# A change to a kernel

A Trainium2 kernel in raw Bass. Each change is traced through the code before it is run; then its result is given, and at the end why.

## The inputs

From the reference program:

~~~python
D_MODEL = 1024
BATCH = 1
SEQ = 512
DEPTH = 1
CHUNK = 64
N_META = 16
PAD_FRONT = (-N_META) % CHUNK
CONV_DIM = D_MODEL
CONV_WIDTH = 31
M_HEADS = 4
M_DV = D_MODEL // M_HEADS
M_DK = M_DV // 2
M_DIM = M_HEADS * M_DV
QK_SCALE = M_DK ** -0.5
N_EXPERTS = 32
TOP_K = 4
D_FF = D_MODEL
SWIGLU_ALPHA = 1.702
SWIGLU_LIMIT = 7.0
MOE_BLOCK = 128
NORM_EPS = 1e-5
NEG_GATE = -1.0e4
GLU_OFF = 0
Q_OFF = GLU_OFF + 2 * CONV_DIM
K_OFF = Q_OFF + M_HEADS * M_DK
V_OFF = K_OFF + M_HEADS * M_DK
I_OFF = V_OFF + M_DIM
F_OFF = I_OFF + M_HEADS
O_OFF = F_OFF + M_HEADS
GC_OFF = O_OFF + M_DIM
GM_OFF = GC_OFF + D_MODEL
N_IN = GM_OFF + D_MODEL
kernel_name = 'hybrid_conformer_mlstm_moe_block'
_drawn_inputs = setup_inputs
def setup_inputs(seed: int = 0) -> dict:
    key = jax.random.key(seed)
    ks = jax.random.split(key, 24)
    D = D_MODEL
    nrm = jax.random.normal
    b_in = 0.02 * nrm(ks[4], (DEPTH, N_IN), jnp.float32)
    b_in = b_in.at[:, F_OFF:O_OFF].add(jnp.linspace(3.0, 6.0, M_HEADS))
    return {
        'x': nrm(ks[0], (BATCH, SEQ, D), jnp.float32),
        'meta_tokens': nrm(ks[1], (N_META, D), jnp.float32),
        'norm_mix_g': 1.0 + 0.02 * nrm(ks[2], (DEPTH, D), jnp.float32),
        'w_in': nrm(ks[3], (DEPTH, D, N_IN), jnp.float32) * D ** -0.5,
        'b_in': b_in,
        'conv_dw_w': nrm(ks[5], (DEPTH, CONV_WIDTH, CONV_DIM), jnp.float32) * CONV_WIDTH ** -0.5,
        'conv_dw_b': 0.02 * nrm(ks[6], (DEPTH, CONV_DIM), jnp.float32),
        'conv_ln_g': 1.0 + 0.02 * nrm(ks[7], (DEPTH, CONV_DIM), jnp.float32),
        'conv_ln_b': 0.02 * nrm(ks[8], (DEPTH, CONV_DIM), jnp.float32),
        'conv_pw_w': nrm(ks[9], (DEPTH, CONV_DIM, D), jnp.float32) * CONV_DIM ** -0.5,
        'conv_pw_b': 0.02 * nrm(ks[10], (DEPTH, D), jnp.float32),
        'mlstm_norm_g': 1.0 + 0.02 * nrm(ks[11], (DEPTH, M_DIM), jnp.float32),
        'mlstm_out_w': nrm(ks[12], (DEPTH, M_DIM, D), jnp.float32) * M_DIM ** -0.5,
        'w_out': nrm(ks[13], (DEPTH, D, D), jnp.float32) * D ** -0.5,
        'norm_ffn_g': 1.0 + 0.02 * nrm(ks[14], (DEPTH, D), jnp.float32),
        'router_w': nrm(ks[15], (DEPTH, D, N_EXPERTS), jnp.float32) * D ** -0.5,
        'router_b': 0.01 * nrm(ks[16], (DEPTH, N_EXPERTS), jnp.float32),
        'expert_w1': nrm(ks[17], (DEPTH, N_EXPERTS, D, 2 * D_FF), jnp.float32) * D ** -0.5,
        'expert_b1': 0.02 * nrm(ks[18], (DEPTH, N_EXPERTS, 2 * D_FF), jnp.float32),
        'expert_w2': nrm(ks[19], (DEPTH, N_EXPERTS, D_FF, D), jnp.float32) * D_FF ** -0.5,
        'expert_b2': 0.02 * nrm(ks[20], (DEPTH, N_EXPERTS, D), jnp.float32),
        'final_norm_g': 1.0 + 0.02 * nrm(ks[21], (D,), jnp.float32),
    }
def setup_inputs(seed=0):
    import zlib
    import numpy as np
    out = dict(_drawn_inputs(seed))
    spreads = {}
    factors = {'expert_b1': 5.495, 'expert_b2': 6.268, 'final_norm_g': 2.746}
    for name, (base, spread) in spreads.items():
        noise = np.random.default_rng([zlib.crc32(name.encode()), seed]).standard_normal(out[name].shape)
        drawn = base * np.exp(spread * noise) if base else spread * noise
        out[name] = jnp.asarray(drawn.astype(out[name].dtype))
    for name, factor in factors.items():
        out[name] = (out[name] * factor).astype(out[name].dtype)
    return out
~~~

## The kernel

This version passes the check below. Parts that the changes do not touch are left out, as marked.

~~~python
import concourse.bass as bass
from concourse import mybir
from contextlib import ExitStack
import numpy as np
F32 = mybir.dt.float32
F32R = mybir.dt.float32r
BF16 = mybir.dt.bfloat16
I32 = mybir.dt.int32
U32 = mybir.dt.uint32
ACT = mybir.ActivationFunctionType
ALU = mybir.AluOpType
AX = mybir.AxisListType
P = 128
D = 1024
# ... lines 15 to 19 left out
TT = SEQ // P
# ... lines 21 to 32 left out
NE = 32
# ... lines 34 to 60 left out
PARTS = 3
# ... lines 62 to 72 left out
def hybrid_block(nc, x, meta_tokens, norm_mix_g, w_in, b_in, conv_dw_w, conv_dw_b, conv_ln_g, conv_ln_b,
# ... lines 74 to 76 left out
    with ctx:
        def sem(name):
            return ctx.enter_context(nc.semaphore(name))
# ... lines 80 to 191 left out
        earlier = in_stage("earlier", [P, P], BF16)
# ... lines 193 to 212 left out
        u2T = in_stage("u2T", [P, 2, KT, P])
        bias_rest = in_stage("bias_rest", [PARTS * NE, 3 * D])
        bias_parts = in_stage("bias_parts", [PARTS * NE, 3 * D], BF16)
        expert_row = in_stage("expert_row", [PARTS * NE, NE + 1], BF16)
        row_pick = in_stage("row_pick", [PARTS * NE, 32], BF16)
        assert ffn_at[0] <= gates_at + chan
        y_in = at("y_in", [P, TT, TOPK, D], F32, ring_end - TT * TOPK * size([P, D]))
        u2_dram = nc.dram_tensor("u2_rows", [SEQ, D], F32).ap()
        y_dram = nc.dram_tensor("y_rows", [SEQ * TOPK * CG, GRP], F32).ap()
        table = nc.dram_tensor("slot_table", [PASSES * SLOTS * NE, 1], I32).ap()
        square_sum = small[:, 0:5]
        row_rstd = small[:, 5:10]
        minus_half = small[:, 10:11]
        if_bias = small[:, 11:12]
        m_prev = small[0:HEADS, 12:17]
        minus_m_end = small[0:HEADS, 17:22]
        den_inv = small[:, 22:26]
        head_square = small[:, 26:30]
        head_rstd = small[:, 30:34]
        head_scale = small[:, 34:38]
        q_bias = small[:, 38:42]
        h_square = small[:, 42:46]
        h_rstd = small[:, 46:50]
        f_square = small[:, 50:54]
        f_rstd = small[:, 54:58]
        ln_rstd = small[:, 58:62]
        banks = ctx.enter_context(nc.psum_tensor("banks", [P, 8, 512], F32)).ap()
        x_in = [sem(f"x_in{i}") for i in range(TT)]
        meta_in, g_in, vecs_in, ifw_in, vb_in = sem("meta_in"), sem("g_in"), sem("vecs_in"), sem("ifw_in"), sem("vb_in")
        consts_made, ifw_zeroed = sem("consts_made"), sem("ifw_zeroed")
        squared, rstd_made, scaled = sem("squared"), sem("rstd_made"), sem("scaled")
        u_transposed, u_hi_made, u_lo_made = sem("u_transposed"), sem("u_hi_made"), sem("u_lo_made")
        vecs_transposed, vecs_made = sem("vecs_transposed"), sem("vecs_made")
        ifw_hi_made, ifw_lo_made, if_mm, if_rows = sem("ifw_hi_made"), sem("ifw_lo_made"), sem("if_mm"), sem("if_rows")
        w_in_sem = [sem("w_loaded0"), sem("w_loaded1")]
        w_hi_made = [sem("w_hi_made0"), sem("w_hi_made1")]
        w_lo_made = [sem("w_lo_made0"), sem("w_lo_made1")]
        mm_done = sem("mm_done")
        glu_sig = sem("glu_sig")
        glu_out = sem("glu_out")
        qk_out, v_out = sem("qk_out"), sem("v_out")
        sig_out = sem("sig_out")
        conv_step, dve_step, act_step, pool_step = sem("conv_step"), sem("dve_step"), sem("act_step"), sem("pool_step")
        abs_f, softplus, m_rows, gate_rows_made = sem("abs_f"), sem("softplus"), sem("m_rows"), sem("gate_rows_made")
        ln_mm, centered, squares_made, summed_up, var_made, rstd_bc_made = sem("ln_mm"), sem("centered"), sem("squares_made"), sem("summed_up"), sem("var_made"), sem("rstd_bc_made")
        normed, silu_made, silu_hi_made, silu_lo_made = sem("normed"), sem("silu_made"), sem("silu_hi_made"), sem("silu_lo_made")
        cols_mm, cols_made = sem("cols_mm"), sem("cols_made")
        head_mm, e_made, d_made, head_out = sem("head_mm"), sem("e_made"), sem("d_made"), sem("head_out")
        kt_mm, kw_made, outer_mm, state_out = sem("kt_mm"), sem("kw_made"), sem("outer_mm"), sem("state_out")
        h_mm, den_made, h_squared, h_scaled, tok_made = sem("h_mm"), sem("den_made"), sem("h_squared"), sem("h_scaled"), sem("tok_made")
        ht_mm, ht_gated, h_hi_made, h_lo_made, og_made = sem("ht_mm"), sem("ht_gated"), sem("h_hi_made"), sem("h_lo_made"), sem("og_made")
        pw_out, ow_out, mixed, mix_hi_made, mix_lo_made = sem("pw_out"), sem("ow_out"), sem("mixed"), sem("mix_hi_made"), sem("mix_lo_made")
        res_in, wo_out = sem("res_in"), sem("wo_out")
        stored = sem("stored")
        gf_in, router_in, u2_made, u2_stored = sem("gf_in"), sem("router_in"), sem("u2_made"), [sem(f"u2_stored{i}") for i in range(TT)]
        u2_mm, u2T_made, logits_mm, place_mm = sem("u2_mm"), sem("u2T_made"), sem("logits_mm"), sem("place_mm")
        moe_consts, mask_made, dest_made, table_set, table_written = sem("moe_consts"), sem("mask_made"), sem("dest_made"), sem("table_set"), sem("table_written")
        table_in, tables_made, passes_made, shifted, gate_exp = sem("table_in"), sem("tables_made"), sem("passes_made"), sem("shifted"), sem("gate_exp")
# ... lines 271 to 277 stand in the diff
        bias_in, bias_mm, bias_made = sem("bias_in"), sem("bias_mm"), sem("bias_made")
        y_loaded = [sem(f"y_loaded{i}") for i in range(TT + 1)]
        last_g_in, summed, out_made = sem("last_g_in"), sem("summed"), sem("out_made")
        PAIR_TICKS = 8
        def pair_tick(n, k):
            return n * PAIR_TICKS + (PAIR_TICKS + k)
        def w_source(stage_pair, s, j):
            m, a0, b0, step = {
                QK_PAIR: (w_in[0], Q_OFF, K_OFF, GRP),
                V_PAIR: (w_in[0], V_OFF, V_OFF + GRP, 2 * GRP),
                PW_PAIR: (conv_pw_w[0], 0, GRP, 2 * GRP),
                OW_PAIR: (mlstm_out_w[0], 0, GRP, 2 * GRP),
                WO_PAIR: (w_out[0], 0, GRP, 2 * GRP),
            }[stage_pair]
            return m.rearrange("(k p) n -> p k n", p=P)[:, :, bass.ds(j * step + (b0 if s else a0), GRP)]
        def slot_of(unit):
            return (unit + (unit >= GATES_AFTER)) % 3
        def w_loads(n):
            return 32 * min(n + 1, QK_PAIR) + 16 * max(n + 1 - QK_PAIR, 0)
        SIG_OFFS = (GC_OFF, O_OFF, GM_OFF)
        IDX = 3 + TG
        last_part = slice(NE * (PARTS - 1), NE * PARTS)
        block = ctx.enter_context(nc.Block())
        @block.sync
        def _(sp):
            def load_pair(n, source, first=False):
                for s in range(2):
                    if not first:
                        sp.wait_ge(w_lo_made[s], n)
                    sp.dma_start(stage[:, s], source(s)).then_inc(w_in_sem[s], 16)
            def load_glu(n, first=False):
                for s in range(2):
                    if not first:
                        sp.wait_ge(w_lo_made[s], n)
                    for part, off in enumerate((0, GATE_OFF)):
                        cols = win[:, :, bass.ds(n * GRP + (off + P * s), P)]
                        sp.dma_start(stage[:, s, :, P * part:P * (part + 1)], cols).then_inc(w_in_sem[s], 16)
            win = w_in[0].rearrange("(k p) n -> p k n", p=P)
            xt = x[0].rearrange("(i p) d -> i p d", p=P)
            for i in range(TT):
                sp.dma_start(x_sb[:, i], xt[i]).then_inc(x_in[i], 16)
            sp.dma_start(meta_sb, meta_tokens).then_inc(meta_in, 16)
            load_glu(0, first=True)
            b2 = b_in[0]
            rows = [(B_A, b2[0:V_OFF], V_OFF // P), (B_SIG, b2[GC_OFF:GC_OFF + D], KT), (B_SIG + KT, b2[O_OFF:O_OFF + D], KT),
                    (B_SIG + 2 * KT, b2[GM_OFF:GM_OFF + D], KT), (LN_G, conv_ln_g[0], KT), (LN_B, conv_ln_b[0], KT),
                    (PW_B, conv_pw_b[0], KT), (MN_G, mlstm_norm_g[0], KT), (DW_B, conv_dw_b[0], KT)]
            for r, src, n in rows:
                sp.dma_start(vec_rows[r:r + n], src.rearrange("(r c) -> r c", c=P)).then_inc(vecs_in, 16)
            sp.dma_start(tap_rows, conv_dw_w[0]).then_inc(vecs_in, 16)
            with nc.allow_non_contiguous_dma(reason="8 biases"):
                for r, off in ((0, I_OFF), (F_ROW, F_OFF)):
                    sp.dma_start(if_bias[r:r + HEADS], b2[off:off + HEADS].rearrange("(r c) -> r c", c=1)).then_inc(vecs_in, 16)
            sp.dma_start(vb_bc, b_in[:, V_OFF:V_OFF + D].to_broadcast([P, D])).then_inc(vb_in, 16)
            with sp.Fori(1, 4) as j:
                load_glu(j)
            for stage_pair in (QK_PAIR, V_PAIR):
                for j in range(2):
# ... lines 336 to 373 left out
            for m in range(PARTS):
                sp.dma_start(bias_rest[NE * m:NE * (m + 1), 0:2 * D], expert_b1[0]).then_inc(bias_in, 16)
                sp.dma_start(bias_rest[NE * m:NE * (m + 1), 2 * D:3 * D], expert_b2[0]).then_inc(bias_in, 16)
# ... lines 377 to 408 left out
        def _(pool):
# ... lines 410 to 444 left out
            for s in range(2):
                pool.wait_ge(w_hi_made[s], 1)
                nc.gpsimd.tensor_tensor(w_lo[:, s], stage[:, s], w_hi[:, s].bitcast(F32), ALU.subtract).then_inc(w_lo_made[s], 1)
            pool.wait_ge(ifw_hi_made, 1)
            nc.gpsimd.tensor_tensor(wif_lo, wif, wif_hi.bitcast(F32), ALU.subtract).then_inc(ifw_lo_made, 1)
            def split_pair(n):
                for s in range(2):
                    pool.wait_ge(w_hi_made[s], n + 1)
                    pool.wait_ge(mm_done, pair_tick(n, 8 if s else 2) - PAIR_TICKS)
                    nc.gpsimd.tensor_tensor(w_lo[:, s], stage[:, s], w_hi[:, s].bitcast(F32),
                                            ALU.subtract).then_inc(w_lo_made[s], 1)
# ... lines 456 to 495 left out
            for m in range(PARTS):
# ... lines 497 to 521 left out
            with pool.Fori(0, passes) as q:
                with pool.Fori(0, NE) as e:
                    n = q * NE + e
                    nc.gpsimd.tensor_copy(row_now, row_of[:, :, bass.ds(n, 1)].rearrange("p t o -> p (t o)")).then_inc(idx_step, 1)
                    pool.wait_ge(xs_used, n + 2)
# ... lines 527 to 546 left out
        def _(act):
# ... lines 548 to 661 left out
                head_exp(j)
            act.wait_ge(summed_up, 2)
            sigmoid_pair(4)
            for k in range(KT):
                act.wait_ge(normed, k + 1)
                nc.scalar.activation(conv[:, k], conv[:, k], ACT.Silu, scale=vec[:, LN_G + k:LN_G + k + 1],
                                     bias=vec[:, LN_B + k:LN_B + k + 1]).then_inc(silu_made, 1)
            sigmoid_pair(5)
            def scaled_keys(c):
                n = P if c else META
                act.wait_ge(kt_mm, c + 1)
                act.wait_ge(outer_mm, HEADS * c)
                for h in range(HEADS):
                    nc.scalar.activation(kw_sb[0:n, h], banks[0:n, 1, P * h:P * (h + 1)], ACT.Copy,
                                         scale=cols[0:n, c, W_ROW + h:W_ROW + h + 1]).then_inc(kw_made, 1)
            scaled_keys(0)
            for i in range(TT):
                act.wait_ge(den_made, i + 1)
                act.wait_ge(ht_mm, 2 * i)
                for h in range(HEADS):
                    nc.scalar.activation(h_tok[:, h], banks[:, 4 + h, 0:DV], ACT.Square, scale=den_inv[:, h:h + 1],
                                         accum_out=head_square[:, h:h + 1]).then_inc(h_squared, 1)
                if i + 1 < TT:
                    scaled_keys(i + 1)
                act.wait_ge(h_scaled, i + 1)
                act.wait_ge(h_squared, HEADS * (i + 1))
                for h in range(HEADS):
                    nc.scalar.activation(h_tok[:, h], banks[:, 4 + h, 0:DV], ACT.Copy,
                                         scale=head_scale[:, h:h + 1]).then_inc(tok_made, 1)
                for f in range(2):
                    act.wait_ge(ht_gated, 2 * i + f + 1)
                    nc.scalar.activation(h_hi[:, 4 * f:4 * f + 4, P * i:P * (i + 1)],
                                         gates[:, OG + 4 * f:OG + 4 * f + 4, P * i:P * (i + 1)], ACT.Copy).then_inc(h_hi_made, 1)
                act.wait_ge(silu_made, KT)
                act.wait_ge(mm_done, pair_tick(SIG_PAIR + 5, 8))
                for k in SILU_TILES[i]:
                    nc.scalar.activation(silu_hi[:, k], conv[:, k], ACT.Copy).then_inc(silu_hi_made, 1)
            for n in range(PW_PAIR, OW_PAIR + 1):
                for s in range(2):
                    split_hi(n + 1, s)
            for n in range(KT):
                if n == 4:
                    split_hi(WO_PAIR, 0)
                act.wait_ge(mixed, n + 1)
                nc.scalar.activation(mix_hi[:, n], gates[:, GC + n], ACT.Copy).then_inc(mix_hi_made, 1)
            split_hi(WO_PAIR, 1)
            for s in range(2):
                split_hi(WO_PAIR + 1, s)
            for s in range(2):
                act.wait_ge(w_lo_made[s], WO_PAIR + 2)
            for i in range(TT):
                act.wait_ge(wo_out, TT + i + 1)
                nc.scalar.activation(u2[:, i], h_res[:, i], ACT.Square, accum_out=h_square[:, i:i + 1]).then_inc(squared, 1)
                if i:
                    u2T_part(act, i - 1)
            u2T_part(act, TT - 1)
            act.wait_ge(bias_in, 16 * 2 * PARTS)
            nc.scalar.activation(bias_parts, bias_rest, ACT.Copy).then_inc(bias_split, 1)
# ... lines 720 to 731 stand in the diff
            def pick_rows(e):
                nc.scalar.activation(row_pick, expert_row[:, bass.ds(e, 1)].to_broadcast([PARTS * NE, 32]), ACT.Copy).then_inc(bias_made, 1)
            act.wait_ge(moe_consts, 3)
            pick_rows(0)
            act.wait_ge(passes_made, 1)
            passes = act.value_load(n_passes[0:1, 0:1], min_val=1, max_val=PASSES)
            with act.Fori(0, passes) as q:
                with act.Fori(0, NE) as e:
                    n = q * NE + e
                    act.wait_ge(bias_mm, n * 2 + 1)
                    nc.scalar.activation(bias1, banks[:, 3].rearrange("p (h n) -> p h n", h=2), ACT.Copy).then_inc(bias_made, 1)
                    act.wait_ge(bias_mm, n * 2 + 2)
                    nc.scalar.activation(bias2, banks[:, 4, 0:GRP], ACT.Copy).then_inc(bias_made, 1)
                    pick_rows(e + 1)
                    def sigmoid(t):
                        act.wait_ge(glu_made, n * TG + (t + 1))
                        nc.scalar.activation(sig[:, t], hid[:, t, 0:GRP], ACT.Sigmoid, scale=ALPHA).then_inc(sig_made, 1)
                    for t in range(TG):
                        sigmoid(t)
                    act.wait_ge(xs_used, n + 2)
                    for m in range(2):
                        nc.scalar.activation(xT[:, 4 * m:4 * m + 4], banks[:, m, 0:4 * SLOTS].rearrange("p (k s) -> p k s", s=SLOTS),
                                             ACT.Copy).then_inc(xT_made, 1)
            for i in range(TT):
                act.wait_ge(summed, i + 1)
                nc.scalar.activation(y_in[:, i, 0], h_res[:, i], ACT.Square, accum_out=f_square[:, i:i + 1]).then_inc(squared, 1)
        @block.tensor
        def _(pe):
            def product(dst, stationary, moving, k):
                a, b = stationary
                c, d = moving
                for n, (l, r) in enumerate(((a, c), (b, c), (a, d))):
                    last = nc.tensor.matmul(dst, l, r, start=(k == 0 and n == 0), stop=(k == KT - 1 and n == 2))
                return last
            def weights(s, k, c):
                return w_hi[:, s, k, P * c:P * (c + 1)], w_lo[:, s, k, P * c:P * (c + 1)]
            def channel_tile(s, c, src, dst, span, ticks=None):
                hi, lo = src
                for k in range(KT):
                    last = product(dst, weights(s, k, c), (hi[:, k, span], lo[:, k, span]), k)
                if ticks:
                    last.then_inc(mm_done, ticks)
            u = (u_hi, u_lo)
            halves = [slice(HALF * h, HALF * (h + 1)) for h in range(2)]
            main = slice(META, NT)
            pe.wait_ge(consts_made, 1)
            for j in range(2 * TT + 1):
                i, h = j // 2, j % 2
                pe.wait_ge(scaled, i + 1)
                if j >= 6:
                    pe.wait_ge(u_lo_made, j - 5)
                if i < TT:
                    for k in range(4):
                        col = P * (4 * h + k)
                        last = nc.tensor.transpose(banks[:, j % 6, P * k:P * (k + 1)], x_sb[:, i, col:col + P], ident)
                else:
                    for k in range(KT):
                        last = nc.tensor.transpose(banks[:, j % 6, META * k:META * (k + 1)], meta_sb[:, P * k:P * (k + 1)],
# ... lines 790 to 958 left out
            for j in range(2):
                for s in range(2):
                    if j or s:
                        pointwise(j, s)
            pe.wait_ge(h_lo_made, 2 * TT)
            for j in range(2):
                for s in range(2):
                    wait_weights(OW_PAIR + j, s)
                    for c in range(GT):
                        if j:
                            pe.wait_ge(ow_out, 2 * s + c + 1)
                        elif s:
                            pe.wait_ge(pw_out, 4 + c + 1)
                        channel_tile(s, c, (h_hi, h_lo), banks[:, 2 * s + c], whole, 3 if s else 1)
            pe.wait_ge(pw_out, KT)
            for j in range(2):
                if j:
                    pe.wait_ge(ow_out, KT)
                for s in range(2):
                    wait_weights(WO_PAIR + j, s)
                    if j == 0 and s == 0:
                        for k in range(KT):
                            pe.wait_ge(mix_lo_made, k + 1)
                            for i in range(TT):
                                span = slice(P * i, P * (i + 1))
                                last = product(banks[:, 4 + i, 0:GRP], (mix_hi[:, k, span], mix_lo[:, k, span]), (w_hi[:, 0, k], w_lo[:, 0, k]), k)
                        last.then_inc(mm_done, 2)
                        continue
                    for i in range(TT):
                        token_tile(s, (mix_hi, mix_lo), banks[:, 4 * (1 - j) + i, GRP * s:GRP * (s + 1)],
                                   slice(P * i, P * (i + 1)), (3 if i == TT - 1 else 1) if s else (2 if i == TT - 1 else None))
            pe.wait_ge(router_in, 32)
            pe.wait_ge(wo_out, TT)
            def row_transposes(i):
                pe.wait_ge(u2_made, i + 1)
                for f in range(2):
                    if i >= 2:
                        pe.wait_ge(u2T_made, 2 * (i - 2) + f + 1)
                    for k in range(4):
                        col = P * (4 * f + k)
                        last = nc.tensor.transpose(banks[:, 4 * (1 - i % 2) + f, P * k:P * (k + 1)], u2[:, i, col:col + P], ident)
                    last.then_inc(u2_mm, 1)
            def places(i):
                pe.wait_ge(wo_out, 2 * TT)
                pe.wait_ge(moe_consts, 2)
                pe.wait_ge(mask_made, min(i + 1, TT))
                if i:
                    pe.wait_ge(dest_made, i)
                for m in range(min(i + 1, TT)):
                    last = nc.tensor.matmul(banks[:, 2, 0:NE], earlier if m == i else all_ones, mask[:, m],
                                            start=m == 0, stop=m == min(i, TT - 1))
                last.then_inc(place_mm, 1)
            def no_rows(m):
                nc.tensor.matmul(banks[:, X_BANKS[m], 0:4 * SLOTS].rearrange("p (k s) -> p k s", s=SLOTS), zeros,
                                 zeros[:, 0:SLOTS].unsqueeze(1).to_broadcast([P, 4, SLOTS]), start=True, stop=False)
            def first_rows(m, i):
                pe.wait_ge(in_slot_made, i + 1)
                for k in range(4):
# ... lines 1017 to 1024 stand in the diff
                    row_transposes(i + 1)
                pe.wait_ge(u2T_made, 2 * (i + 1))
                if i >= 2:
                    pe.wait_ge(mask_made, i - 1)
                for k in range(KT):
                    last = nc.tensor.matmul(banks[:, 6 + i % 2, 0:NE], u2T[:, i % 2, k], w_router[:, k], start=k == 0, stop=k == KT - 1)
                last.then_inc(logits_mm, 1)
                if i:
                    places(i - 1)
                if i == 1:
# ... lines 1035 to 1049 stand in the diff
                    last = nc.tensor.transpose(banks[:, k // 4, SLOTS * (k % 4):SLOTS * (k % 4 + 1)], xs[:, P * k:P * (k + 1)],
                                               ident[0:SLOTS, 0:SLOTS])
                last.then_inc(xs_used, 1)
            pe.wait_ge(passes_made, 1)
            passes = pe.value_load(n_passes[0:1, 0:1], min_val=1, max_val=PASSES)
            with pe.Fori(0, passes) as q:
                with pe.Fori(0, NE) as e:
                    n = q * NE + e
                    def hidden(k, t):
                        for g in range(CG):
                            units = w1_ring[k].rearrange("p h (c g j) -> p g (h c) j", g=CG, j=64)[:, g]
                            last = nc.tensor.matmul(banks[32 * g:32 * (g + 1), t].rearrange("p (c j) -> p c j", j=64),
# ... lines 1062 to 1069 stand in the diff
                            pe.wait_ge(y_made, n * TG + 1)
                            pe.wait_ge(bias_made, n * 3 + 1)
                        for t in range(TG):
                            last = hidden(k, t)
                        last.then_inc(ring_used[k], 1)
                        if k == KT - LATE - 1:
                            for g in range(CG):
                                last = nc.tensor.matmul(
                                    banks[32 * g:32 * (g + 1), 3].rearrange("p (c j) -> p c j", j=64), row_pick,
                                    bias_parts[:, 0:2 * D].rearrange("p (c g j) -> p g c j", g=CG, j=64)[:, g],
                                    start=True, stop=True, tile_position=(0, 32 * g))
                            last.then_inc(bias_mm, 1)
                            for g in range(CG):
                                last = nc.tensor.matmul(banks[32 * g:32 * (g + 1), 4, 0:GRP], row_pick,
                                                        bias_parts[:, 2 * D + GRP * g:2 * D + GRP * (g + 1)],
                                                        start=True, stop=True, tile_position=(0, 32 * g))
                            last.then_inc(bias_mm, 1)
                    for k in range(KT - LATE, KT):
                        pe.wait_ge(ring_in[k], (n + 1) * 16)
                    for t in range(TG):
                        for k in range(KT - LATE, KT):
                            last = hidden(k, t)
                            if t == TG - 1 and k < KT - 1:
                                last.then_inc(ring_used[k], 1)
                        last.then_inc(hid_mm, 1)
                    def second(t):
                        pe.wait_ge(bias_made, n * 3 + 3)
                        pe.wait_ge(actT_made, n * TG + (t + 1))
                        for k in range(KT):
                            if t == 0 and k % 2 == 0:
                                pe.wait_ge(ring_in[W1C + k // 2], (n + 1) * 16)
                            for g in range(CG):
                                last = nc.tensor.matmul(banks[32 * g:32 * (g + 1), 3 + t, 0:GRP], actT[:, t, k],
                                                        w2_ring[k // 2][:, k % 2, GRP * g:GRP * (g + 1)],
                                                        start=k == 0, stop=k == KT - 1, tile_position=(0, 32 * g))
                            if t == TG - 1 and k % 2 == 1 and k < KT - 1:
                                last.then_inc(ring_used[W1C + k // 2], 1)
                        last.then_inc(y_mm, 1)
                    second(0)
                    pe.wait_ge(actT_made, n * TG + 2)
                    x_transposes(n + 1)
                    second(1)
                    second(2)
        def scale_out(dve, i):
            if i == 0:
                dve.wait_ge(last_g_in, 16)
            dve.wait_ge(rstd_made, CHUNKS + TT + i + 1)
            nc.vector.scalar_tensor_tensor(out=h_res[:, i], in0=h_res[:, i], scalar=f_rstd[:, i:i + 1], in1=last_g,
                                           op0=ALU.mult, op1=ALU.mult).then_inc(out_made, 1)
        @block.vector
        def _(dve):
            steps = [0]
            def chain(ins):
                steps[0] += 1
                ins.then_inc(dve_step, 1)
                dve.wait_ge(dve_step, steps[0])
            dve.wait_ge(g_in, 16)
            def scaled_rows(i):
# ... lines 1128 to 1131 left out
            def low_part(j):
# ... lines 1133 to 1140 left out
                nc.vector.tensor_tensor(u_lo[span], src, u_hi[span].bitcast(F32), ALU.subtract).then_inc(u_lo_made, 1)
# ... lines 1142 to 1155 left out
            def gate_scans():
                dve.wait_ge(softplus, 1)
                chain(nc.vector.scalar_tensor_tensor(out=f_row, in0=f_row, scalar=0.0, in1=t_row, op0=ALU.min, op1=ALU.subtract))
                chain(nc.vector.tensor_tensor_scan(b_row, keep_row, f_row, 0.0, ALU.mult, ALU.add))
                chain(nc.vector.tensor_tensor(gate_rows[0:HEADS], i_row, b_row, ALU.subtract))
# ... lines 1161 to 1223 left out
            def head_probs(h):
                one = bass.ds(h, 1)
                dve.wait_ge(head_mm, h + 1)
                for i in range(TT):
                    nc.vector.scalar_tensor_tensor(out=probs[:, one, P * i:P * (i + 1)], in0=banks[:, 1:2, P * i:P * (i + 1)],
                                                   scalar=cols[:, i + 1, one], in1=maskpos.unsqueeze(1), op0=ALU.subtract,
# ... lines 1230 to 1240 left out
            nc.vector.tensor_tensor(conv, conv, banks[:, 0:1].to_broadcast([P, KT, SEQ]), ALU.subtract).then_inc(centered, 1)
# ... lines 1242 to 1261 left out
            for i in range(TT):
# ... lines 1263 to 1277 left out
                for f in range(2):
                    dve.wait_ge(h_hi_made, 2 * i + f + 1)
                    span = (slice(None), slice(4 * f, 4 * f + 4), slice(P * i, P * (i + 1)))
                    nc.vector.tensor_tensor(h_lo[span], gates[:, OG:OG + KT][span], h_hi[span].bitcast(F32),
                                            ALU.subtract).then_inc(h_lo_made, 1)
                for k in SILU_TILES[i]:
                    dve.wait_ge(silu_hi_made, k + 1)
                    nc.vector.tensor_tensor(silu_lo[:, k], conv[:, k], silu_hi[:, k].bitcast(F32), ALU.subtract).then_inc(silu_lo_made, 1)
            for j in range(2):
                for t in range(4):
                    dve.wait_ge(mm_done, pair_tick(PW_PAIR + j, (1 + t) if t < 2 else 3 * t - 1))
                    g = gates[:, GC + 4 * j + t]
                    nc.vector.scalar_tensor_tensor(out=g, in0=banks[:, PW_BANKS[t]], scalar=vec[:, PW_B + 4 * j + t:PW_B + 4 * j + t + 1],
                                                   in1=g, op0=ALU.add, op1=ALU.mult).then_inc(pw_out, 1)
            for j in range(2):
                for t in range(4):
                    n = 4 * j + t
                    dve.wait_ge(mm_done, pair_tick(OW_PAIR + j, (1 + t) if t < 2 else 3 * t - 1))
                    g, m = gates[:, GC + n], gates[:, GM + n]
                    nc.vector.tensor_tensor(m, m, banks[:, t], ALU.mult).then_inc(ow_out, 1)
                    dve.wait_ge(ow_out, n + 1)
                    nc.vector.tensor_tensor(g, g, m, ALU.add).then_inc(mixed, 1)
                    dve.wait_ge(mix_hi_made, n + 1)
                    nc.vector.tensor_tensor(mix_lo[:, n], g, mix_hi[:, n].bitcast(F32), ALU.subtract).then_inc(mix_lo_made, 1)
            dve.wait_ge(res_in, 16)
            for j in range(2):
                for i in range(TT):
                    dve.wait_ge(mm_done, pair_tick(WO_PAIR + j, 3 + i if i < TT - 1 else 8))
                    r = h_res[:, i, 512 * j:512 * (j + 1)]
                    nc.vector.tensor_tensor(r, r, banks[:, 4 * (1 - j) + i], ALU.add).then_inc(wo_out, 1)
            dve.wait_ge(gf_in, 16)
            for i in range(TT):
                dve.wait_ge(rstd_made, CHUNKS + i + 1)
                nc.vector.scalar_tensor_tensor(out=u2[:, i], in0=h_res[:, i], scalar=h_rstd[:, i:i + 1], in1=gf_bc,
                                               op0=ALU.mult, op1=ALU.mult).then_inc(u2_made, 1)
            dve.wait_ge(router_in, 32)
            dve.wait_ge(moe_consts, 2)
            def choose(i):
                dve.wait_ge(logits_mm, i + 1)
                chain(nc.vector.tensor_tensor(logits[:, i], banks[:, 6 + i % 2, 0:NE], rb_bc, ALU.add))
                chain(nc.vector.max(best[:, i], logits[:, i]))
                chain(nc.vector.max_index(best_idx[:, i], best[:, i], logits[:, i]))
                chain(nc.vector.tensor_copy(expert_f[:, i], best_idx[:, i, 0:TOPK]))
                chain(nc.vector.tensor_tensor(one_hot[:, i], expert_id.unsqueeze(1).to_broadcast([P, TOPK, NE]),
                                              expert_f[:, i].unsqueeze(2).to_broadcast([P, TOPK, NE]), ALU.is_equal))
                with nc.allow_low_precision(reason="ones and zeros"):
                    nc.vector.tensor_reduce(mask[:, i], one_hot[:, i].rearrange("p k e -> p e k"), axis=AX.X, op=ALU.add).then_inc(mask_made, 1)
            def find_slots(i):
                dve.wait_ge(place_mm, i + 1)
                nc.vector.scalar_tensor_tensor(out=in_slot[:, i], in0=slot_no, scalar=banks[:, 2, 0:1],
                                               in1=mask[:, i, 0:1].to_broadcast([P, SLOTS]), op0=ALU.is_equal,
                                               op1=ALU.mult).then_inc(in_slot_made, 1)
                chain(nc.vector.tensor_tensor(picked[:, i], one_hot[:, i], banks[:, 2, 0:NE].unsqueeze(1).to_broadcast([P, TOPK, NE]),
                                              ALU.mult))
                chain(nc.vector.tensor_reduce(place[:, i], picked[:, i], axis=AX.X, op=ALU.add))
                nc.vector.scalar_tensor_tensor(out=dest[:, TOPK * i:TOPK * (i + 1)], in0=place[:, i], scalar=float(NE), in1=expert_f[:, i],
                                               op0=ALU.mult, op1=ALU.add).then_inc(dest_made, 1)
            for i in range(TT):
                choose(i)
                if i:
# ... lines 1338 to 1355 stand in the diff
            dve.wait_ge(rows_in, 16 * CG * TG)
            nc.vector.tensor_scalar(row_of, row_of, float(CG), group_of, ALU.mult, ALU.add).then_inc(tables_made, 1)
            passes = dve.value_load(n_passes[0:1, 0:1], min_val=1, max_val=PASSES)
            STEPS = 4 * TG
            with dve.Fori(0, passes) as q:
                with dve.Fori(0, NE) as e:
                    n = q * NE + e
                    k = [0]
                    def own(ins):
                        k[0] += 1
                        ins.then_inc(ffn_step, 1)
                        dve.wait_ge(ffn_step, n * STEPS + k[0])
                    def clamped(t):
                        dve.wait_ge(hid_mm, n * TG + (t + 1))
                        own(nc.vector.tensor_tensor(hid[:, t], banks[:, t], bias1.rearrange("p h n -> p (h n)"), ALU.add))
                        nc.vector.tensor_scalar(hid[:, t, 0:GRP], hid[:, t, 0:GRP], LIMIT, None, ALU.min).then_inc(glu_made, 1)
                        own(nc.vector.tensor_scalar(hid[:, t, GRP:2 * GRP], hid[:, t, GRP:2 * GRP], LIMIT, -LIMIT, ALU.min, ALU.max))
                    def activated(t):
                        lin = hid[:, t, GRP:2 * GRP]
                        dve.wait_ge(glu_made, n * TG + (t + 1))
                        own(nc.vector.scalar_tensor_tensor(out=lin, in0=lin, scalar=1.0, in1=hid[:, t, 0:GRP], op0=ALU.add, op1=ALU.mult))
                        dve.wait_ge(sig_made, n * TG + (t + 1))
                        own(nc.vector.tensor_tensor(act_v[:, t].rearrange("p (c q j) -> p c j q", q=2, j=32),
                                                    lin.rearrange("p (c j q) -> p c j q", q=2, j=32),
                                                    sig[:, t].rearrange("p (c j q) -> p c j q", q=2, j=32), ALU.mult))
                        nc.vector.transpose(actT[:, t].rearrange("p k s -> p (k s)"), act_v[:, t]).then_inc(actT_made, 1)
                    dve.wait_ge(bias_made, n * 3 + 2)
                    for t in range(TG):
                        clamped(t)
                        activated(t)
                    assert k[0] == STEPS
                    dve.wait_ge(bias_made, n * 3 + 3)
                    dve.wait_ge(idx_step, n * IDX + 3)
                    for t in range(TG):
                        dve.wait_ge(y_mm, n * TG + (t + 1))
                        nc.vector.tensor_tensor(y_out[:, t], banks[:, 3 + t, 0:GRP], bias2, ALU.add).then_inc(y_made, 1)
            for i in range(TT):
                dve.wait_ge(y_loaded[i], 16)
                for j in range(TOPK):
                    if i == TT - 1 and j == 2:
                        dve.wait_ge(y_loaded[TT], 16)
                    ins = nc.vector.scalar_tensor_tensor(out=h_res[:, i], in0=y_in[:, i, j], scalar=gate_w[:, i, j:j + 1], in1=h_res[:, i],
                                                         op0=ALU.mult, op1=ALU.add)
                    if j < TOPK - 1:
                        chain(ins)
                    else:
                        ins.then_inc(summed, 1)
                if i:
                    scale_out(dve, i - 1)
            scale_out(dve, TT - 1)
_INS = ['x', 'meta_tokens', 'norm_mix_g', 'w_in', 'b_in', 'conv_dw_w', 'conv_dw_b', 'conv_ln_g', 'conv_ln_b',
        'conv_pw_w', 'conv_pw_b', 'mlstm_norm_g', 'mlstm_out_w', 'w_out', 'norm_ffn_g', 'router_w', 'router_b',
        'expert_w1', 'expert_b1', 'expert_w2', 'expert_b2', 'final_norm_g']
_OUTS = [((1, SEQ, D), 'float32')]
def kernel(**inputs):
    import numpy as _np
    import concourse.bacc as _bacc
    from concourse import mybir as _mybir
# ... lines 1414 to 1426 left out
~~~

## The check

Each version is built for the chip and then run in the instruction-level simulator with its race detector on. The run must end, and the outputs must be finite and agree with the reference within bounds. A version can fail by a data race, a semaphore race, a deadlock, NaN or inf, wrong values, a read of memory that it has not written, or a refusal by the build. The simulator fills memory that was never written with NaN and refuses most reads of bytes that still belong to an earlier tile.

## Change 1, to the kernel above

~~~diff
--- before.py
+++ after.py
@@ -271,7 +271,7 @@
         ring_in = [sem(f"ring_in{c}") for c in range(RING)]
         ring_used = [sem(f"ring_used{c}") for c in range(RING)]
         xs_in, xs_used, xT_made, idx_step = sem("xs_in"), sem("xs_used"), sem("xT_made"), sem("idx_step")
-        in_slot_made = sem("in_slot_made")
+        in_slot_made, rows_mm = sem("in_slot_made"), sem("rows_mm")
         hid_mm, glu_made, sig_made, actT_made = sem("hid_mm"), sem("glu_made"), sem("sig_made"), sem("actT_made")
         y_mm, y_made, y_stored, ffn_step = sem("y_mm"), sem("y_made"), sem("y_stored"), sem("ffn_step")
         bias_split, rows_in = sem("bias_split"), sem("rows_in")
@@ -720,12 +720,12 @@
             act.wait_ge(shifted, 1)
             nc.scalar.activation(gate_w, gate_w, ACT.Exp).then_inc(gate_exp, 1)
             act.wait_ge(mm_done, pair_tick(WO_PAIR + 1, 8))
-            act.wait_ge(xs_used, 1)
             for m in range(2):
+                act.wait_ge(xs_used if m else rows_mm, 1)
                 nc.scalar.activation(xT[:, 4 * m:4 * m + 4], banks[:, X_BANKS[m], 0:4 * SLOTS].rearrange("p (k s) -> p k s", s=SLOTS),
                                      ACT.Copy).then_inc(xT_made, 1)
             act.wait_ge(bias_split, 2)
-            for m in range(1, PARTS):
+            for m in reversed(range(1, PARTS)):
                 nc.scalar.activation(bias_parts[NE * m:NE * (m + 1)], bias_rest[NE * m:NE * (m + 1)], ACT.Copy).then_inc(bias_split, 1)
             act.wait_ge(bias_split, PARTS + 2)
             nc.scalar.activation(bias_parts[last_part], bias_rest[last_part], ACT.Copy).then_inc(bias_split, 1)
@@ -1017,8 +1017,8 @@
                     col = P * (4 * m + k)
                     last = nc.tensor.matmul(banks[:, X_BANKS[m], SLOTS * k:SLOTS * (k + 1)], u2[:, i, col:col + P], in_slot[:, i],
                                             start=False, stop=i == TT - 1 and k == 3)
-                if i == TT - 1 and m == 1:
-                    last.then_inc(xs_used, 1)
+                if i == TT - 1:
+                    last.then_inc(rows_mm if m == 0 else xs_used, 1)
             row_transposes(0)
             for i in range(TT):
                 if i + 1 < TT:
@@ -1035,15 +1035,15 @@
                     no_rows(0)
                 elif i:
                     first_rows(0, i - 2)
+            places(TT - 1)
             no_rows(1)
             first_rows(1, 0)
-            places(TT - 1)
             first_rows(1, 1)
-            for m in range(2):
-                first_rows(m, TT - 2)
+            first_rows(0, TT - 2)
+            first_rows(0, TT - 1)
             places(TT)
-            for m in range(2):
-                first_rows(m, TT - 1)
+            for i in range(TT - 2, TT):
+                first_rows(1, i)
             def x_transposes(n):
                 pe.wait_ge(xs_in, n * 16)
                 for k in range(KT):
@@ -1062,8 +1062,9 @@
                                                     xT[:, k, 32 * t:32 * (t + 1)], units,
                                                     start=k == 0, stop=k == KT - 1, tile_position=(0, 32 * g))
                         return last
-                    pe.wait_ge(xT_made, (n + 1) * 2)
                     for k in range(KT - LATE):
+                        if k % 4 == 0:
+                            pe.wait_ge(xT_made, n * 2 + (k // 4 + 1))
                         pe.wait_ge(ring_in[k], (n + 1) * 16)
                         if k == KT - LATE - 1:
                             pe.wait_ge(bias_split, PARTS + 3)
@@ -1338,18 +1339,18 @@
                     find_slots(i - 1)
             find_slots(TT - 1)
             nc.vector.tensor_tensor(gate_w, best[:, :, 0:TOPK], best[:, :, 0:1].to_broadcast([P, TT, TOPK]), ALU.subtract).then_inc(shifted, 1)
+            dve.wait_ge(bias_split, 1)
+            nc.vector.tensor_tensor(bias_rest, bias_rest, bias_parts, ALU.subtract).then_inc(bias_split, 1)
             dve.wait_ge(place_mm, TT + 1)
             chain(nc.vector.reduce_max(count_max, banks[:, 2, 0:NE], axis=AX.X))
             chain(nc.vector.tensor_scalar(over[:, 0:PASSES - 1], steps96, count_max, None, ALU.is_lt))
             chain(nc.vector.tensor_reduce(count_max, over[:, 0:PASSES - 1], axis=AX.X, op=ALU.add))
             nc.vector.tensor_scalar(n_passes, count_max, 1.0, None, ALU.add).then_inc(passes_made, 1)
-            dve.wait_ge(bias_split, 1)
-            nc.vector.tensor_tensor(bias_rest, bias_rest, bias_parts, ALU.subtract).then_inc(bias_split, 1)
             dve.wait_ge(gate_exp, 1)
             chain(nc.vector.tensor_reduce(gate_sum, gate_w, axis=AX.X, op=ALU.add))
             chain(nc.vector.reciprocal(gate_sum, gate_sum))
             chain(nc.vector.tensor_tensor(gate_w, gate_w, gate_sum.unsqueeze(2).to_broadcast([P, TT, TOPK]), ALU.mult))
-            dve.wait_ge(bias_split, PARTS + 1)
+            dve.wait_ge(bias_split, 3)
             nc.vector.tensor_tensor(bias_rest[last_part], bias_rest[last_part], bias_parts[last_part], ALU.subtract).then_inc(bias_split, 1)
             dve.wait_ge(table_in, 16)
             nc.vector.tensor_scalar(token_of, token_of, 2, None, ALU.arith_shift_right).then_inc(tables_made, 1)
~~~

### Trace

1. The diff, in order.
 - Semaphore `rows_mm` is added.
 - ACT prologue: the copy of `X_BANKS[0]` into `xT` waits for `rows_mm`, and the copy of `X_BANKS[1]` for `xs_used`. The two `bias_parts` copies run m=2, then m=1.
 - PE `first_rows`: for i=TT-1, m=0 increments `rows_mm` and m=1 increments `xs_used`.
 - PE prologue: `places(TT - 1)` moves ahead of `no_rows(1)`. Half 0 finishes before `places(TT)`, half 1 after it.
 - PE expert loop: one wait for `xT_made` of `(n + 1) * 2` becomes a wait for `n * 2 + (k // 4 + 1)` at k=0 and k=4.
 - DVE: the full `bias_rest` subtract moves before the `place_mm` wait. The last-part subtract waits for `bias_split` 3 instead of 4.

2. New semaphore and prologue counts. With TT=4, `first_rows(0, 3)` gives `rows_mm` 1 and `first_rows(1, 3)` gives `xs_used` 1. Each is incremented once in the prologue, as before for `xs_used`. The loop's `xs_used` wait of n+2 still counts one prologue increment plus one per `x_transposes`. The matmul carrying `rows_mm` is the last of half 0. The Trainium skill (TensorE page) states that matmuls complete in program order, so all of half 0 has landed. The counts close.

3. Can ACT's read of `X_BANKS[0]` collide with PE? After `rows_mm`, PE writes bank 2 in `places(4)` and `X_BANKS[1]` in `first_rows(1, 2)` and `first_rows(1, 3)`. The two X banks each take columns 0 to 4*SLOTS-1 and hold separate open sums, so they have to differ. The definition of `X_BANKS` is left out. ACT also writes half 0 of `xT` while PE still reads `u2` and `in_slot`. The address of `xT` is left out too, so an overlap there cannot be judged.

4. PE prologue order, tested for a cycle. `places(3)` waits for `mask_made` 4 and `dest_made` 3. These come from `choose(3)` and `find_slots(2)`, which need `logits_mm` 4 and `place_mm` 3, both issued inside the loop. `first_rows(0, 3)` waits for `in_slot_made` 4 from `find_slots(3)`, which needs `place_mm` 4 from `places(3)`, already issued. `places(4)` waits for `dest_made` 4 from the same `find_slots(3)`. No wait points forward. `no_rows(1)` runs later than before, after one more wait, and still precedes `first_rows(1, 0)`, so the zeroing matmul opens that bank's sum.

5. DVE's moved subtract. It waits for `bias_split` 1, from ACT's full copy `nc.scalar.activation(bias_parts, bias_rest, ACT.Copy)`. That copy stands before ACT's `shifted` wait and needs `u2T_part(act, TT - 1)` and `bias_in`. DVE has issued `shifted` before its new wait, and the transposes for u2T are inside the PE loop. The SP waits before the bias loads are partly left out. On the printed lines there is no cycle. The subtract does not use `chain`, so `steps` keeps its count.

6. `bias_split` by hand, with PARTS=3: ACT copy 1, DVE subtract 2, ACT m=2 copy 3, then ACT m=1 and DVE last-part in either order to 5, then ACT's final copy 6.
 - Can DVE's wait for 3 be met by the wrong copy? Only ACT increments between 2 and 3, its queue is strict FIFO, and m=2 is first. `last_part` is partitions 64 to 95, which is exactly m=2, so the right rows have been copied.
 - While DVE subtracts partitions 64 to 95, ACT m=1 reads and writes partitions 32 to 63. These are disjoint.
 - ACT's wait for `PARTS + 2` = 5 needs both concurrent increments, and PE's wait for 6 needs all. The order of increments 4 and 5 does not matter. This place closes.

7. The split `xT_made` wait, data side. ACT makes two increments per expert. For n=0: k=0 waits for 1 and k=4 waits for 2. For n=5: 11 and 12. For n=31: 63 and 64. `hidden(k, t)` reads `xT[:, k]`; half 0 holds k=0..3 and half 1 holds k=4..7. If KT - LATE exceeds 4, the k=4 wait precedes every use of half 1. LATE is left out, so that part stays conditional.

8. The split wait, PSUM side. Did the old wait protect anything besides `xT`? `x_transposes(n + 1)` writes `banks[:, k // 4, ...]`: bank 0 for k=0..3 and bank 1 for k=4..7. ACT then evacuates with `banks[:, m, 0:4 * SLOTS]`, m=0 from bank 0 and m=1 from bank 1, after `act.wait_ge(xs_used, n + 2)`. `hidden(k, t)` writes `banks[32 * g:32 * (g + 1), t]`, and every t runs at k=0: `for t in range(TG): last = hidden(k, t)`. `second(2)` and bias bank 3 beside `3 + t` give TG=3, so t covers banks 0, 1 and 2.

9. Trips n=0 to n=1 by hand. In trip 0, PE issues `x_transposes(1)`, filling banks 0 and 1 and raising `xs_used` to 2. It then issues `second(1)` and `second(2)`. ACT copies bank 0 (`xT_made` 3), then bank 1 (`xT_made` 4). In trip 1, PE at k=0 waits for `xT_made` 1*2+1 = 3, then `ring_in[0]` 32, then issues `hidden(0, 0)` into bank 0 and `hidden(0, 1)` into bank 1 with start=True. Value 3 shows only that bank 0 was read. ACT's read of bank 1 raises 4, which PE first waits for at k=4, if at all.

10. Does another wait order ACT's bank 1 read before that write?
 - `second(1)` and `second(2)` wait for `bias_made` 3 and for `actT_made` 2 and 3. `actT_made` 3 rests on `sig_made` 3, and ACT issues that sigmoid before both `xT` copies. `bias_made` 3 is earlier still.
 - `ring_in[0]` is a weight-load completion; its issuing lines are left out, and the printed ACT loop issues no such load.
 - The `y_made`, `bias_made` and `bias_split` waits stand at k == KT - LATE - 1, and the first two count older ACT or DVE work. If that k were 0 they would still not cover the `xT` copy.
 
 No printed edge covers the read. ACT's later work follows the copy but is not awaited at k=0.

11. Consequence. ACT's read of bank 1, partitions 0 to 127, and PE's `hidden(0, 1)` write to the same bank and quadrants are unordered from trip 1 on. The Trainium skill (PSUM page) says that a TensorE write and a ScalarE read in one bank and quadrant at once collide and that hardware does not arbitrate. In elapsed time, `second(1)` and `second(2)` may give ACT room to finish, so values might even come out right. The missing order remains.

12. Weighing. The bias reordering, DVE move and prologue order hold on the printed lines. The certain fault is the relaxed `xT_made` wait: it admits `hidden(0, 1)` into bank 1 after only bank 0 has been evacuated, on every trip after the first. The possible `xT` overlap and the value of LATE rank below it and would be races too. The forecast is a data race on PSUM bank 1 between PE and ACT.

Verdict before the run: it fails with a data race (chance of passing: 6 in 100).

### Result

The version failed with a data race.

~~~text
PsumBankConflict: PSUM bank conflict (core 0): PE WRITE(banks) and the earlier Activation READ(banks) both use PSUM bank 0, partitions 0-31, and nothing orders them: the earlier instruction is Activation instruction #229 and engine PE is only synchronized with Activation instructions through #228.
Prior Instruction I-1546 : ACT Activation wait:S[xs_used]>=1 out=[dt.float32@xT_147_set+384:[[768, 128], [1, 384]]] in=[dt.float32@banks_set:[[4096, 128], [1, 384]], 0, 1, 0] func=ActivationFunctionType.Copy  update:S[xT_made]++1
Current Instruction I-5151 :  PE Matmult wait:S[ring_in0]>=R[PE_tmp_5148] out=[dt.float32@banks_set:[[4096, 32], [1, 512]]] in=[dt.float32@w1_ring0_103_set:[[2048, 128], [256, 8], [1, 64]], dt.float32@xT_147_set:[[768, 128], [1, 32]]] start_tensor_calc=True stop_tensor_calc=False tile_size=(128, 32) tile_position=(0, 0) 
~~~

## Trying a fix

Steps 9 to 12 blame the right line, the split `xT_made` wait, but place the collision in bank 1 from trip 1 on. The message shows it already in trip 0, in bank 0. Activation #229 waits for `xs_used` 1 and writes `xT` at +384, so it is the prologue copy of `X_BANKS[1]`, and its input shows that this bank is 0. At n=0, k=0 PE waits for `xT_made` 1, which the copy of `X_BANKS[0]` alone supplies. `hidden(0, 0)` then writes bank 0. At n=1, value 3 likewise leaves ACT's bank 1 read open to `hidden(0, 1)`. A repair must order both evacuations before the first hidden matmul. As k=0 writes all TG banks, no half can start alone, so the full wait belongs ahead of k=0.

~~~diff
--- before.py
+++ after.py
@@ -1063,7 +1063,6 @@
                                                     start=k == 0, stop=k == KT - 1, tile_position=(0, 32 * g))
                         return last
+                    pe.wait_ge(xT_made, (n + 1) * 2)
                     for k in range(KT - LATE):
-                        if k % 4 == 0:
-                            pe.wait_ge(xT_made, n * 2 + (k // 4 + 1))
                         pe.wait_ge(ring_in[k], (n + 1) * 16)
                         if k == KT - LATE - 1:
~~~

Value 2 in trip 0 and 4 in trip 1 require both copies, so banks 0 and 1 have been read before `hidden` writes either. The counts still close, and no new wait points forward, because both copies depend only on earlier PE work. The early half-0 evacuation, the moved subtract and the reversed bias copies stay. Their `bias_split` order may not have been exercised fully, and left-out users of `place_mm` or `passes_made` remain a small risk. Chance of passing: 88 in 100.

The patched version passed the check.

The passing run bears out that waiting for both `xT_made` increments closes the race in every trip; the version was not run on a chip. The patch cures it and gives up the split start; the early half-0 copy stays, untested alone. The forecast's "both copies depend only on earlier PE work" is false: the prologue copies also follow `act.wait_ge(shifted, 1)`, which DVE's work satisfies. That adds no cycle. In trip 0 "banks 0 and 1 have been read" is not supported either: `X_BANKS[0]` is left out, and `no_rows(0)` opens its sum at i=1, before `row_transposes(3)` writes banks 0 and 1, so it should be neither. Bank 0, the reported one, is `X_BANKS[1]` and is read before the wait passes. "A repair must order both evacuations before the first hidden matmul" holds for trip 0 but is too strict after it: there `hidden(0, 0)` needs only the bank 0 copy, and `hidden(0, 1)` needs both.

## Why change 1 failed

A TensorE write may not enter a bank and quadrant that ScalarE may still be reading. The PSUM page of the Trainium skill has such a pair raise `PSUM_COLLISION` with wrong data, so on a chip the kernel would go wrong whenever the two overlap. Before the change, the one wait for `(n + 1) * 2` served both as data order for `xT` and as release of the banks it was copied from.

The trace in hindsight. Steps 8 to 10 decided it: the old wait also guarded PSUM, and the new one admits PE after one copy.

Steps 11 and 12 hold for the bank 1 pair but start the fault too late: "from trip 1 on" and "on every trip after the first". Trip 0 already races, on bank 0 against a prologue copy, which the forecast of "PSUM bank 1" missed.

Step 5 is false in part: "the transposes for u2T are inside the PE loop"; `row_transposes(0)` stands before it. Step 4's "after one more wait" undercounts: `places(3)` puts two new ones, `mask_made` 4 and `dest_made` 3, ahead of `no_rows(1)`.

Step 3 rested on the left-out `X_BANKS`, whose second entry the message settles. Its doubt over an `xT` overlap raised nothing in the passing run; step 7's doubt over LATE does not arise in the patched version, where the wait at k=4 is gone.

To carry over. When a wait for all copies out of PSUM is split by the data each matmul reads, check every bank that the first matmuls write against the copies still pending, starting with the prologue's copies in trip 0.
